# A change to a kernel

A Trainium2 kernel in Tile. Each change is traced through the code before it is run; then its result is given, and at the end why.

## The inputs

From the reference program:

~~~python
D_MODEL = 2048
BATCH = 1
SEQ = 256
DEPTH = 2
GRID_W = 64
CTX_LEN = 256
D_POOL = D_MODEL // 2
D_ATTN = D_MODEL // 2
D_MIX = D_POOL + D_ATTN
POOL_WINDOWS = (2, 4, 8, 16)
N_POOL_GROUPS = len(POOL_WINDOWS)
POOL_GROUP = D_POOL // N_POOL_GROUPS
DIFF_HEAD_DIM = 64
N_DIFF_HEADS = D_ATTN // (2 * DIFF_HEAD_DIM)
V_HEAD_DIM = 2 * DIFF_HEAD_DIM
ROPE_PAIRS = DIFF_HEAD_DIM // 4
ROPE_BASE = 10000.0
Q_BLOCK = 128
EPS = 1e-6
O_POOL_V = 0
O_POOL_G = O_POOL_V + D_POOL
O_Q = O_POOL_G + D_POOL
O_K = O_Q + D_ATTN
O_V = O_K + D_ATTN
O_ATTN_G = O_V + D_ATTN
D_IN = O_ATTN_G + D_ATTN
DEPTH_2 = 1
N_MEM = 256
RET_HEADS = 8
RET_QK_DIM = 128
RET_V_DIM = 256
D_RET_QK = RET_HEADS * RET_QK_DIM
D_RET_V = RET_HEADS * RET_V_DIM
RET_CHUNK = 128
RNN_WIDTH = D_MODEL
RNN_BLOCKS = 16
RNN_BLOCK = RNN_WIDTH // RNN_BLOCKS
RNN_CONV = 4
RG_C = 8.0
XA_HEADS = 4
XA_HEAD_DIM = D_MODEL // XA_HEADS
D_FF = 5632
FFN_CONV = 3
NORM_EPS = 1e-6
GN_EPS = 1e-5
MAX_POS_OFFSET = 1024
def setup_inputs(seed=0):
    out = dict(first_inputs(seed))
    for name, value in second_inputs(seed + 1).items():
        if name != "x":
            out[name + "_2"] = value
    return out
def setup_inputs(seed=0):
    import zlib
    import numpy as np
    out = dict(_drawn_inputs(seed))
    spreads = {}
    factors = {'norm_w': 3.715,
     'pool_scale': 5.678,
     'q_norm_w': 8.0,
     'k_norm_w': 8.0,
     'lambda_q1': 2.942,
     'lambda_q2': 2.676,
     'lambda_k2': 3.469,
     'subln_w': 20.636,
     'norm_mix_w_2': 8.0,
     'ret_gn_w_2': 54.577,
     'rnn_conv_b_2': 51.295,
     'rg_w_a_2': 2.829,
     'rg_b_a_2': 200.0,
     'rg_b_x_2': 64.0,
     'norm_xa_w_2': 37.03,
     'norm_mem_w_2': 36.611,
     'norm_ffn_w_2': 37.057,
     'ffn_conv_b_2': 64.0,
     'final_norm_w_2': 20.086}
    for name, (base, spread) in spreads.items():
        noise = np.random.default_rng([zlib.crc32(name.encode()), seed]).standard_normal(out[name].shape)
        drawn = base * np.exp(spread * noise) if base else spread * noise
        out[name] = __import__('jax').numpy.asarray(drawn.astype(out[name].dtype))
    for name, factor in factors.items():
        out[name] = (out[name] * factor).astype(out[name].dtype)
    return out
~~~

## The kernel

This version passes the check below. Parts that the changes do not touch are left out, as marked.

~~~python
import math
from collections import deque
from contextlib import ExitStack
import numpy as np
import concourse.bass as bass
import concourse.tile as tile
from concourse import mybir
F32 = mybir.dt.float32
F32R = mybir.dt.float32r
I32 = mybir.dt.int32
AF = mybir.ActivationFunctionType
ALU = mybir.AluOpType
PSUM = bass.MemoryType.PSUM
DRAM = bass.MemoryType.DRAM
P = 128
D = 2048
KT = D // P
T = 256
EPS = 1e-6
GN_EPS = 1e-5
RG_C = 8.0
D_FF = 5632
O_POOL_V, O_POOL_G, O_Q, O_K, O_V, O_G = 0, 1024, 2048, 3072, 4096, 5120
POOL_WINDOWS = (2, 4, 8, 16)
RSQRT_MAGIC = 0x5F3759DF
ROUND_MAGIC = 12582912.0
XA_SCALE = 512 ** -0.5
def shape_constants():
    c = {}
    c["c_ident"] = np.eye(P, dtype=np.float32)
    c["c_ones"] = np.ones((P, P), np.float32)
    sel = np.zeros((P, 2), np.float32)
    for g in range(4):
        for j in range(2):
            sel[32 * g + j, j] = 1.0
    c["c_sel"] = sel
    f32 = np.float32
    inv = f32(10000.0) ** (-np.arange(16, dtype=f32) / f32(16))
    t = np.arange(T)
    row, col = (t // 64).astype(f32), (t % 64).astype(f32)
    ar, ac = row[:, None] * inv, col[:, None] * inv
    cs = np.concatenate([np.cos(ar), np.cos(ar), np.cos(ac), np.cos(ac)], 1)
    sn = np.concatenate([-np.sin(ar), np.sin(ar), -np.sin(ac), np.sin(ac)], 1)
    c["c_rope"] = np.stack([cs, sn], 0).astype(f32).reshape(2, 2, P, 64)
    edge = np.zeros((4, 2, 8), np.float32)
    for g, w in enumerate(POOL_WINDOWS):
        h = w // 2
        for i in range(h):
            edge[g, 0, i] = 1.0 / (i + h)
            edge[g, 1, i] = 1.0 / min(w, h + (h - i))
    c["c_edge"] = edge.reshape(64)
    m = np.arange(P)[:, None]
    n = np.arange(2 * P)[None, :]
    dec = np.zeros((8, P, 2 * P), np.float32)
    for h in range(8):
        gamma = 1.0 - 2.0 ** (-5.0 - h)
        dec[h] = np.where(n >= m, gamma ** np.maximum(n - m, 0).astype(np.float64) * P ** -0.5, 0.0)
    c["c_decay"] = dec
    c["c_invf"] = f32(10000.0) ** (-np.arange(0, 64, dtype=f32) * f32(2.0) / f32(P))
    return c
class Side:
    def __init__(self):
        self.q = deque()
    def add(self, gen):
        self.q.append(gen)
    def pump(self, n=1):
        while n > 0 and self.q:
            try:
                next(self.q[0])
                n -= 1
            except StopIteration:
                self.q.popleft()
    def drain(self, gen=None):
        while self.q and (gen is None or gen in self.q):
            self.pump(1)
def build(nc, tc, I, out, stop=None, probe=None):
    with ExitStack() as ctx:
        _build(ctx, nc, tc, I, out, stop, probe)
def _build(ctx, nc, tc, I, out, stop, probe):
    pe, dve, act, pool, sp = nc.tensor, nc.vector, nc.scalar, nc.gpsimd, nc.sync
    NST, NW = 6, 5
    ADA_BUFS = 3
    PRI_E = 300
    cst = ctx.enter_context(tc.tile_pool(name="cst", bufs=1))
    wst = ctx.enter_context(tc.tile_pool(name="wst", bufs=NST))
    wsp = ctx.enter_context(tc.tile_pool(name="wsp", bufs=NW))
    blkp = ctx.enter_context(tc.tile_pool(name="blk", bufs=24))
    s2p = ctx.enter_context(tc.tile_pool(name="s2", bufs=8))
    smp = ctx.enter_context(tc.tile_pool(name="sm", bufs=32))
    accp = ctx.enter_context(tc.tile_pool(name="acc", bufs=4, space=PSUM))
    psp = ctx.enter_context(tc.tile_pool(name="ps", bufs=2, space=PSUM))
    tpp = ctx.enter_context(tc.tile_pool(name="tp", bufs=2, space=PSUM))
    drp = ctx.enter_context(tc.tile_pool(name="dr", bufs=1, space=DRAM))
    def blk(shape, dt=F32):
        return blkp.tile(list(shape), dt, tag="blk", name="blk")
    def s2(shape, dt=F32):
        return s2p.tile(list(shape), dt, tag="s2", name="s2")
    def sm(n):
        if n <= 8:
            return smp.tile([P, n], F32, tag="sm", name="sm")
        return smp.tile([P, n], F32, tag="sml", name="sml", bufs=6)
    def acc(shape=(P, 512)):
        return accp.tile(list(shape), F32, tag="acc", name="acc")
    def ps(shape=(P, 512)):
        return psp.tile(list(shape), F32, tag="ps", name="ps")
    def tp(shape=(P, 512)):
        return tpp.tile(list(shape), F32, tag="tp", name="tp")
    def const(shape, name, dt=F32):
        return cst.tile(list(shape), dt, tag=name, name=name)
    def dram(shape, name):
        return drp.tile(list(shape), F32, tag=name, name=name)
    def mm(o, l, r, start, stop):
        pe.matmul(o, l, r, start=start, stop=stop, skip_group_check=True)
    def tt(o, a, b, op, eng=dve):
        eng.tensor_tensor(out=o, in0=a, in1=b, op=op)
    def stt(o, a, s, b, op0, op1, eng=dve):
        eng.scalar_tensor_tensor(out=o, in0=a, scalar=s, in1=b, op0=op0, op1=op1)
    def ts(o, a, s1, op0, s2_=None, op1=None, eng=dve):
        if op1 is None:
            eng.tensor_scalar(out=o, in0=a, scalar1=s1, scalar2=None, op0=op0)
        else:
            eng.tensor_scalar(out=o, in0=a, scalar1=s1, scalar2=s2_, op0=op0, op1=op1)
    def actf(o, a, f, **kw):
        act.activation(out=o, in_=a, func=f, **kw)
    MUL, ADD, SUB = ALU.mult, ALU.add, ALU.subtract
    def flat2(t):
        names = "abcd"[:len(t.shape) - 1]
        return t.rearrange(f"p {' '.join(names)} -> p ({' '.join(names)})")
    def bc(ap, axis, n):
        u = ap.unsqueeze(axis)
        shape = list(u.shape)
        shape[axis] = n
        return u.to_broadcast(shape)
    def rstd(ss, k, inv_n, eps):
        v, y, t = sm(k), sm(k), sm(k)
        ts(v, ss, inv_n, MUL, eps, ADD)
        ts(y.bitcast(I32), v.bitcast(I32), 1, ALU.logical_shift_right)
        ts(y.bitcast(I32), y.bitcast(I32), -1, MUL, RSQRT_MAGIC, ADD)
        for _ in range(3):
            tt(t, y, y, MUL)
            stt(t, t, -0.5, v, MUL, MUL)
            stt(y, t, 1.5, y, ADD, MUL)
        return y
    units = []
    def w_loads(w, rows, cols):
        n0, res = 0, []
        for c0, n in cols:
            res.append((n0, n, w[rows[0]:rows[1], c0:c0 + n].rearrange("(k p) n -> p k n", p=P)))
            n0 += n
        return res
    def plan_w(key, w, cols, groups=range(4)):
        for u, g in enumerate(groups):
            units.append(("w", (key, u), w_loads(w, (g * 512, (g + 1) * 512), cols)))
    def plan_ada(l, i):
        c, g = divmod(i, 4)
        units.append(("a", ("ada", l, i), w_loads(I["w_ada"][l], (g * 512, (g + 1) * 512), [(c * 512, 512)])))
    class Stream:
        def __init__(self):
            self.pos = self.loaded = self.splitted = 0
            self.st, self.w = {}, {}
        def _loads(self):
            while self.loaded < 2 * len(units):
                j = self.loaded - NST
                if j >= 0 and not (j < self.pos or (units[j // 2][0] == "w" and j < self.splitted)):
                    break
                t = wst.tile([P, 2, 512], F32, tag="st", name="st")
                i, h = divmod(self.loaded, 2)
                for n0, n, src in units[i][2]:
                    sp.dma_start(t[:, :, n0:n0 + n], src[:, 2 * h:2 * h + 2])
                self.st[self.loaded] = t
                self.loaded += 1
        def prefetch(self):
            self._loads()
        def _ahead(self):
            while self.splitted < self.loaded:
                j = self.splitted
                if units[j // 2][0] == "w":
                    if len(self.w) == NW:
                        break
                    st = self.st.pop(j)
                    hi = wsp.tile([P, 2, 512], F32R, tag="hi", name="hi")
                    lo = wsp.tile([P, 2, 512], F32R, tag="lo", name="lo")
                    act.copy(hi, st)
                    tt(lo, st, hi.bitcast(F32), SUB)
                    self.w[j] = (hi, lo)
                self.splitted += 1
                self._loads()
        def half(self, key, h):
            j = self.pos
            assert j % 2 == h and units[j // 2][1] == key, (units[j // 2][1], key)
            self._loads()
            self._ahead()
            self.pos += 1
            return self.st.pop(j) if units[j // 2][0] == "a" else self.w.pop(j)
    W = Stream()
    side = Side()
    heads = Side()
    N_FIRST = 4
    PE_CH = ((0, 8), (0, 9), (0, 10), (0, 11), (1, 0), (1, 1), (1, 2), (1, 3))
    DVE_CH = ((1, 8), (1, 9), (1, 10), (1, 11), (1, 4), (1, 5), (1, 6), (1, 7))
    L0_ada = []
    for pc, dc in zip(PE_CH, DVE_CH):
        for u in range(4):
            L0_ada += [(pc[0], 4 * pc[1] + u), (dc[0], 4 * dc[1] + u)]
    def plan():
        for i in range(N_FIRST):
            plan_ada(0, i)
        for i in range(28):
            c, u = divmod(i, 4)
            g = c % 4
            nm = "xa_w_k_2" if c < 4 else "xa_w_v_2"
            units.append(("w", ((nm, g), u), w_loads(I[nm][0], (u * 512, (u + 1) * 512), [(g * 512, 512)])))
            if i + N_FIRST < 32:
                plan_ada(0, i + N_FIRST)
        for l in range(2):
            a = len(units)
            for hp in range(4):
                plan_w(("qk", l, hp), I["w_in"][l], [(O_Q + hp * 256, 256), (O_K + hp * 256, 256)])
                plan_w(("vg", l, hp), I["w_in"][l], [(O_V + hp * 256, 256), (O_G + hp * 256, 256)])
            for g in range(4):
                plan_w(("pool", l, g), I["w_in"][l], [(O_POOL_V + g * 256, 256), (O_POOL_G + g * 256, 256)])
            for c in range(4):
                plan_w(("wout", l, c), I["w_out"][l], [(c * 512, 512)], (2, 3, 0, 1))
            if l == 0:
                ws = units[a:]
                del units[a:]
                for w, (al, ai) in zip(ws, L0_ada):
                    units.append(w)
                    plan_ada(al, ai)
                plan_w(("xa_w_v_2", 3), I["xa_w_v_2"][0], [(3 * 512, 512)])
        w2 = I["w_in_2"][0]
        for p_ in range(4):
            plan_w(("rqk", p_), w2, [(p_ * 256, 256), (1024 + p_ * 256, 256)])
            plan_w(("rv", p_), w2, [(2048 + p_ * 512, 512)])
            plan_w(("rg", p_), w2, [(4096 + p_ * 512, 512)])
        for c in range(4):
            plan_w(("xr", c), w2, [(6144 + c * 512, 512)])
            plan_w(("yr", c), w2, [(8192 + c * 512, 512)])
            plan_w(("ga", c), w2, [(10240 + c * 512, 512)])
            plan_w(("pret", c), I["w_proj_ret_2"][0], [(c * 512, 512)])
        for c in range(4):
            plan_w(("gb", c), w2, [(12288 + c * 512, 512)])
            plan_w(("prnn", c), I["w_proj_rnn_2"][0], [(c * 512, 512)])
        for c in range(4):
            plan_w(("mix", c), I["w_mix_out_2"][0], [(c * 512, 512)])
        for c in range(4):
            plan_w(("xq", c), I["xa_w_q_2"][0], [(c * 512, 512)])
        for c in range(4):
            plan_w(("xo", c), I["xa_w_o_2"][0], [(c * 512, 512)])
        for h0, h1 in FFN_HALVES:
            for j in range(h0 // 2, h1 // 2):
                plan_w(("up", j), I["ffn_w_up_2"][0], [(j * 256, 256), (D_FF + j * 256, 256)])
            for c in range(4):
                plan_w(("down", h0, c), I["ffn_w_down_2"][0], [(c * 512, 512)], range(h0 // 4, h1 // 4))
    FFN_HALVES = ((0, 24), (24, 44))
    plan()
    def gemm(key, nu, outs, acts, kts, hook):
        for u in range(nu):
            first, last = u == 0, u == nu - 1
            for h in range(2):
                whi, wlo = W.half((key, u), h)
                for mode, o, tk, wc, fb in outs:
                    for j in range(2):
                        ah, al = acts(kts[4 * u + 2 * h + j])
                        ah, al = ah[:, tk], al[:, tk]
                        wh, wl = whi[:, j, wc], wlo[:, j, wc]
                        if mode == "A":
                            seq = ((ah, wh), (ah, wl), (al, wh))
                        else:
                            seq = ((wh, ah), (wh, al), (wl, ah))
                        e = h + j
                        for n, (l, r) in enumerate(seq):
                            mm(o, l, r, first and e == 0 and n == 0 and fb, last and e == 2 and n == 2)
                hook(u, h)
    sl = slice
    def outs_B(banks, tk, wcol0=0, n=None):
        res, i = [], 0
        for b in banks:
            for j in range(b.shape[1]):
                res.append(("B", b[:, j], tk, sl(wcol0 + i * P, wcol0 + (i + 1) * P), j == 0))
                i += 1
        return res
    XALL = sl(0, T)
    ident = const([P, P], "ident")
    identr = const([P, P], "identr", F32R)
    ones = const([P, P], "ones")
    selt = const([P, 2], "sel")
    edge = const([P, 64], "edge")
    sp.dma_start(ident, I["c_ident"])
    act.copy(identr, ident)
    cs = const([P, 2 * KT + 30], "cs")
    pool.memset(cs, 0.0)
    vrows = [
        ("c", I["c"].rearrange("o (k p) -> (o k) p", p=P)),
        ("c_ctx", I["c_ctx"].rearrange("(k p) -> k p", p=P)),
        ("norm_mem", I["norm_mem_w_2"].rearrange("o (k p) -> (o k) p", p=P)),
        ("gn", I["ret_gn_w_2"].rearrange("o (k p) -> (o k) p", p=P)),
        ("norm_w", I["norm_w"].rearrange("l (k p) -> (l k) p", p=P)),
        ("b_ada", I["b_ada"].rearrange("l (k p) -> (l k) p", p=P)),
        ("pool_scale", I["pool_scale"].rearrange("l (k p) -> (l k) p", p=P)),
        ("subln", I["subln_w"]),
        ("cw", I["rnn_conv_w_2"][0].rearrange("j (k p) -> (j k) p", p=P)),
        ("cb", I["rnn_conv_b_2"].rearrange("o (k p) -> (o k) p", p=P)),
        ("ba", I["rg_b_a_2"].rearrange("o (k p) -> (o k) p", p=P)),
        ("bx", I["rg_b_x_2"].rearrange("o (k p) -> (o k) p", p=P)),
        ("lam", I["rg_lambda_2"].rearrange("o (k p) -> (o k) p", p=P)),
        ("norm_mix", I["norm_mix_w_2"].rearrange("o (k p) -> (o k) p", p=P)),
        ("norm_xa", I["norm_xa_w_2"].rearrange("o (k p) -> (o k) p", p=P)),
        ("norm_ffn", I["norm_ffn_w_2"].rearrange("o (k p) -> (o k) p", p=P)),
        ("fw", I["ffn_conv_w_2"][0].rearrange("j (k p) -> (j k) p", p=P)),
        ("fb", I["ffn_conv_b_2"].rearrange("o (k p) -> (o k) p", p=P)),
    ]
    voff, tot = {}, 0
    for nm, ap in vrows:
        voff[nm] = tot
        tot += ap.shape[0]
    ngr = (tot + P - 1) // P
    vcol = const([P, ngr * P], "vcol")
    def vc(nm, i, n=1):
        return vcol[:, voff[nm] + i:voff[nm] + i + n]
    def load_rows(g, vr):
        pos = 0
        for nm, ap in vrows:
            r, n = 0, ap.shape[0]
            while r < n:
                o = pos % P
                k = min(n - r, P - o)
                if pos // P == g:
                    (pool if g else (sp if nm in ("c", "c_ctx") else act)).dma_start(vr[o:o + k], ap[r:r + k])
                pos += k
                r += k
    def load_vectors():
        for g in range(ngr):
            rows = min(P, tot - g * P)
            if g:
                vr = s2([P, P])
                load_rows(g, vr)
            else:
                vr = vr0
            t = tp([P, P])
            pe.transpose(t[:, :rows], vr[:rows], ident[:rows, :rows])
            act.copy(vcol[:, g * P:g * P + rows], t[:, :rows])
            yield
    mods = [const([P, 48, 2], f"mod{l}") for l in range(2)]
    Acoef = [const([P, KT, 2], f"Ac{l}") for l in range(2)]
    ada_acc = {}
    def ada_unit(l, i):
        c, g = divmod(i, 4)
        st = [W.half(("ada", l, i), h) for h in range(2)]
        if (l, c) in DVE_CH:
            nj = 1 if l == 1 and c >= 8 else 2
            if g == 0:
                ada_acc[1] = [s2p.tile([P, 512], F32, tag="ada", name="ada", bufs=ADA_BUFS) for _ in range(nj)]
            for j in range(4):
                for n, t in enumerate(ada_acc[1]):
                    w, sc = st[j // 2][:, j % 2], cs[:, 2 * (4 * g + j) + n:2 * (4 * g + j) + n + 1]
                    if g == 0 and j == 0:
                        ts(t, w, sc, MUL)
                    else:
                        stt(t, w, sc, t, MUL, ADD)
            if g == 3:
                side.add(ada_fin(l, c, ada_acc[1]))
            return
        b = tp()
        for j in range(4):
            k = 2 * (4 * g + j)
            mm(b[32 * j:32 * j + 32], cs[:, k:k + 32], st[j // 2][:, j % 2], True, True)
        if g == 0:
            ada_acc[0] = s2p.tile([P, 512], F32, tag="ada", name="ada", bufs=ADA_BUFS)
            act.copy(ada_acc[0], b)
        else:
            tt(ada_acc[0], ada_acc[0], b, ADD)
        if g == 3:
            side.add(ada_fin(l, c, ada_acc[0]))
    def ada_fin(l, c, a):
        yield
        b = tp([P, 4, 2])
        nj = 2
        if isinstance(a, list):
            nj = len(a)
            for n in range(4):
                for j, t in enumerate(a):
                    mm(b[:, n, j:j + 1], t[:, n * P:(n + 1) * P], ones[:, 0:1], True, True)
        else:
            for n in range(4):
                mm(b[:, n], a[:, n * P:(n + 1) * P], selt, True, True)
        tt(mods[l][:, 4 * c:4 * c + 4, 0:nj], b[:, :, 0:nj], bc(vc("b_ada", 48 * l + 4 * c, 4), 2, nj), ADD)
        if c in (4, 5, 6, 7):
            k = 4 * (c - 4)
            stt(Acoef[l][:, k:k + 4], mods[l][:, 4 * c:4 * c + 4], 1.0,
                bc(vc("norm_w", 16 * l + k, 4), 2, 2), ADD, MUL)
    def bcast_free(r, nt, dst):
        dg = s2([P, nt, P])
        for t in range(nt):
            ts(dg[:, t], ident, r[:, t:t + 1], MUL)
        b = tp([P, nt * P])
        for t in range(nt):
            mm(b[:, t * P:(t + 1) * P], ones, dg[:, t], True, True)
        act.copy(dst, b)
    def token_sums(ssacc, nt):
        b = tp([P, nt])
        for t in range(nt):
            mm(b[:, t:t + 1], ssacc[:, t * P:(t + 1) * P], ones[:, 0:1], True, True)
        return b
    XT = dram([KT // 2, P, 2, 512], "XT")
    KTD = dram([KT // 2, P, 2, T], "KTD")
    VD = dram([2, P, D], "VD")
    MEMD = dram([KT // 2, P, 2, T], "MEMD")
    def token_loads(srcs, half):
        res = []
        for s in srcs:
            t = blk([P, 1024])
            act.dma_start(t, s[:, half * 1024:(half + 1) * 1024])
            res.append(t)
        return res
    def tok_tiles(a):
        return [a[0, t * P:(t + 1) * P] for t in range(2)]
# ... lines 418 to 452 left out
    def pair_acts(lst):
        return lambda k: (lst[k // 2][:, k % 2, 0], lst[k // 2][:, k % 2, 1])
    xT = [None] * 8
    def x_prep():
        srcs = tok_tiles(I["ctx"]) + tok_tiles(I["x"])
        ss = sm(8)
        for half in range(2):
# ... lines 460 to 497 left out
        def hook(u, h):
            side.pump(1)
            if h:
                if i[0] < 32:
                    ada_unit(0, i[0])
                    i[0] += 1
                if i[0] == 20:
                    side.drain()
                    layer_tables(0)
# ... lines 507 to 516 left out
    def mem_v(g, am, hook):
        banks = [acc() for _ in range(2)]
        outs = [("A", banks[t], sl(t * P, (t + 1) * P), sl(0, 512), True) for t in range(2)]
        gemm(("xa_w_v_2", g), 4, outs, am, range(KT), hook)
        for t, b in enumerate(banks):
            o = s2([P, 512])
            actf(o, b, AF.Copy, scale=rmem[:, t:t + 1])
            last_dma[0] = pool.dma_start(VD[t, :, g * 512:(g + 1) * 512], o)
    last_dma = [None]
    def mem_reload(k2):
        u = s2([P, 2, T])
        pool.dma_start(u, MEMD[k2])
        a = blk([P, 2, 2, T], F32R)
        act.copy(a[:, :, 0], u)
        tt(a[:, :, 1], u, a[:, :, 0].bitcast(F32), SUB)
        mem_acts[k2] = a
    lamt = const([P, 2], "lam")
    CW = const([P, 2, 2, 64], "CW")
    SW = const([P, 2, 2, 64], "SW")
    WQK = const([P, 2, 64], "WQK")
# ... lines 537 to 539 left out
    def lam_init(l):
        return 0.8 - 0.6 * math.exp(-0.3 * l)
# ... lines 542 to 566 left out
    def seg(j):
        return sl(0, T) if j == 1 else sl(T, 2 * T)
    def make_h(l, k, xk):
        u = s2([P, 512])
        a = blk([P, 2, 512], F32R)
        for j in (1, 0):
            s_ = seg(j)
            B = mods[l][:, k, j:j + 1]
            stt(u[:, s_], xk[:, s_], Acoef[l][:, k, j:j + 1], rbm[:, s_], MUL, MUL)
            actf(a[:, 0, s_], u[:, s_], AF.Identity, bias=B)
            stt(a[:, 1, s_], u[:, s_], B, a[:, 0, s_].bitcast(F32), ADD, SUB)
        return a
    class Layer:
        pass
    def layer(l, hT):
        full = l == 0
        M = dram([KT, P, 512], "M0") if full else dram([KT // 2, P, 2, T], "M1")
# ... lines 584 to 586 left out
        def hook(u, h):
            if full and h:
                ada_unit(*L0_ada[nada[0]])
                nada[0] += 1
            heads.pump(1)
            side.pump(1)
        tg = sl(0, 512) if full else sl(T, 512)
        KTS = list(range(KT))
        def qk_chunk(hp):
# ... lines 596 to 613 left out
            for t in order:
                w = 512 if full or t >= 2 else T
                g = w // 64
                raw[t] = s2p.tile([P, w], F32, tag="raw", name="raw", bufs=4)
# ... lines 618 to 697 left out
        def merged_out(k, src):
            if full:
                pool.dma_start(M[k], src)
            else:
                pool.dma_start(M[k // 2, :, k % 2], src)
        def attn(hp):
            qts = (0, 1, 2, 3) if full else (2, 3)
            nq = len(qts)
            jobs = [(hh, i) for hh in range(2) for i in range(nq)]
            stt_ = {}
# ... lines 708 to 732 left out
            def Tr(hh, i):
                a, nk = stt_[hh, i]
                b = tp([P, nk, P])
                for k in range(nk):
                    pe.transpose(b[:, k], a[:, k * P:(k + 1) * P], ident)
                aT = s2([P, nk, P])
                act.copy(aT, b)
                stt_[hh, i] = (aT, nk)
            o4, so = {}, {}
            def AV(hh, i):
                aT, nk = stt_.pop((hh, i))
                if i == 0:
                    o4[hh], so[hh] = s2([P, nq, P]), sm(nq)
                b = tp([P, P])
                for k in range(nk):
                    mm(b, aT[:, k], vS[hp][:, k, hh * P:(hh + 1) * P], k == 0, k == nk - 1)
                dve.tensor_copy(o4[hh][:, i], b)
                actf(b, b, AF.Square, accum_out=so[hh][:, i:i + 1])
            def fin1(hh):
                r = rstd(so[hh], nq, 1.0 / P, EPS)
                tt(o4[hh], o4[hh], bc(r, 2, P), MUL)
            def fin2(hh):
                b = tp([P, nq * P])
                for i in range(nq):
                    pe.transpose(b[:, i * P:(i + 1) * P], o4[hh][:, i], ident)
                m = s2([P, nq * P])
                stt(m, b, subl[:, l:l + 1], gS[hp][:, hh], MUL, MUL)
                merged_out(8 + 2 * hp + hh, m)
            late = deque()
            n = len(jobs)
            for s_ in range(n + 4):
                if s_ < n:
# ... lines 765 to 864 left out
        def last_hook(u, h):
            hook(u, h)
            if h and u < 3:
                heads.drain()
                side.drain()
                msplit(order[u])
# ... lines 871 to 877 left out
        def late():
            msplit(order[3])
            yield
# ... lines 881 to 900 left out
            def hk(u, h):
                hook(u, h)
                if u == 2 and h:
                    side.drain(lt)
                if full and c == 3 and h and u < 2:
                    for k2 in range(4 * u, 4 * u + 4):
                        mem_reload(k2)
# ... lines 908 to 926 left out
    def square_sum(x, first):
        if first:
            actf(ssacc, x, AF.Square)
        else:
            q = s2([P, 512])
            actf(q, x, AF.Square)
            tt(ssacc, ssacc, q, ADD, pool)
# ... lines 934 to 951 left out
    def norm_gen():
        s_ = s2([P, T])
        tt(s_, ssacc[:, 0:T], ssacc[:, T:], ADD)
        yield
        r = rstd(token_sums(s_, 2), 2, 1.0 / D, EPS)
        dve.tensor_copy(rcol, r)
        yield
        bcast_free(rcol, 2, rbm[:, 0:T])
        yield
# ... lines 961 to 963 left out
    R = [dram([KT // 2, P, 2, T], f"R{i}") for i in range(4)]
# ... lines 965 to 981 left out
    def x_rstd():
        r = rstd(token_sums(ssacc, 4), 4, 1.0 / D, EPS)
        yield
        bcast_free(r, 4, rbm)
# ... lines 986 to 1002 left out
    def hook_s(u, h):
        side.pump(1)
    hact = pair_acts(hw)
    rb = rbm[:, 0:T]
    KTS = range(KT)
    def evac_rb(banks, dst):
        for i, b in enumerate(banks):
            tt(dst[:, 2 * i:2 * i + 2], b, bc(rb, 1, 2), MUL)
    def rotary_tables(dst):
        pi_ = smp.tile([P, 2], I32, tag="posi", name="posi", bufs=1)
# ... lines 1013 to 1056 left out
        def hk(u, h):
            side.pump(1)
            if p_ == 0 and u == 2:
                side.drain(ng)
# ... lines 1061 to 1137 left out
    def split(a, o):
        act.copy(a[:, :, 0], o)
        tt(a[:, :, 1], o, a[:, :, 0].bitcast(F32), SUB)
# ... lines 1141 to 1148 left out
    def lru_table():
        lam = vc("lam", 0, KT)
        z, d, q, a_ = (smp.tile([P, KT], F32, tag=f"lt{i}", name="lt", bufs=1) for i in range(4))
# ... lines 1152 to 1167 left out
    RN = dram([KT // 2, P, 2, T], "RN")
    MT = dram([KT // 2, P, 2, T], "MT")
# ... lines 1170 to 1253 left out
    def rnn_split(ks):
        for k in ks:
            t = s2([P, 2, T])
            pool.dma_start(t, RN[k])
            a = blk([P, 2, 2, T], F32R)
            split(a, t)
            rnn_acts.append(a)
            yield
# ... lines 1262 to 1279 left out
    def resid_gemm(key, acts, src, dst, nw, out_acts, after=None):
        for c in range(4):
            xin = [s2([P, 2, T]) for _ in range(2)]
            for i, t in enumerate(xin):
                pool.dma_start(t, R[src][2 * c + i])
            banks = [acc((P, 2, T)) for _ in range(2)]
            gemm((key, c), 4, outs_B(banks, XALL), acts, KTS, hook_s)
            resid_evac(c, banks, xin, None, dst, nw, out_acts)
            if after:
                after(c)
# ... lines 1290 to 1307 left out
        def hk(u, h):
            side.pump(1)
            if hd == 0 and u == 2:
                side.drain(ng)
# ... lines 1312 to 1382 left out
        def hk(u, h):
            side.pump(1)
            if j == 0 and u == 2:
                side.drain(ng)
# ... lines 1387 to 1444 left out
_INS = [
    "x", "c", "ctx", "c_ctx", "norm_w", "w_ada", "b_ada", "w_in", "pool_w", "pool_scale", "q_norm_w", "k_norm_w",
    "lambda_q1", "lambda_k1", "lambda_q2", "lambda_k2", "subln_w", "w_out", "mem_2", "positions_2",
    "norm_mix_w_2", "w_in_2", "ret_gn_w_2", "rnn_conv_w_2", "rnn_conv_b_2", "rg_w_a_2", "rg_b_a_2", "rg_w_x_2",
# ... lines 1449 to 1452 left out
def kernel(**inputs):
# ... lines 1454 to 1456 left out
    arrays, I = {}, {}
    given = {n: np.ascontiguousarray(inputs[n]) for n in _INS}
    given.update(shape_constants())
    for name, a in given.items():
        arrays[f"in_{name}_dram"] = a
        I[name] = nc.dram_tensor(f"in_{name}_dram", a.shape, mybir.dt.from_np(a.dtype), kind="ExternalInput").ap()
    o = nc.dram_tensor("out_0_dram", (1, T, D), F32, kind="ExternalOutput").ap()
# ... lines 1464 to 1468 left out
~~~

## The check

Each version is built for the chip and then run in the instruction-level simulator with its race detector on. The run must end, and the outputs must be finite and agree with the reference within bounds. A version can fail by a data race, a semaphore race, a deadlock, NaN or inf, wrong values, a read of memory that it has not written, or a refusal by the build. The simulator fills memory that was never written with NaN and refuses most reads of bytes that still belong to an earlier tile. Tile gives a tile its slot at its first write; tiles of one tag take their slots in the order in which the code first writes them, while other ready work may be reordered; a deadlock over slots is found when the kernel is built.

## Change 1, to the kernel above

~~~diff
--- before.py
+++ after.py
@@ -79,13 +79,13 @@
 def _build(ctx, nc, tc, I, out, stop, probe):
     pe, dve, act, pool, sp = nc.tensor, nc.vector, nc.scalar, nc.gpsimd, nc.sync
     NST, NW = 6, 5
-    ADA_BUFS = 3
+    ADA_BUFS = 2
     PRI_E = 300
     cst = ctx.enter_context(tc.tile_pool(name="cst", bufs=1))
     wst = ctx.enter_context(tc.tile_pool(name="wst", bufs=NST))
     wsp = ctx.enter_context(tc.tile_pool(name="wsp", bufs=NW))
     blkp = ctx.enter_context(tc.tile_pool(name="blk", bufs=24))
-    s2p = ctx.enter_context(tc.tile_pool(name="s2", bufs=8))
+    s2p = ctx.enter_context(tc.tile_pool(name="s2", bufs=9))
     smp = ctx.enter_context(tc.tile_pool(name="sm", bufs=32))
     accp = ctx.enter_context(tc.tile_pool(name="acc", bufs=4, space=PSUM))
     psp = ctx.enter_context(tc.tile_pool(name="ps", bufs=2, space=PSUM))
~~~

### Trace

1. The hunk, line by line.
 - `ADA_BUFS = 3` becomes 2: tag "ada" of pool `s2p`, SBUF tiles `[P, 512]` F32, used by both branches of `ada_unit`.
 - `bufs=8` becomes `bufs=9` on `s2p`: the pool default, used by tag "s2". Tags "ada" and "raw" pass their own `bufs`.
 - No index, PSUM tag or semaphore is written differently.

2. Does it still fit? An "ada" slot is 512 x 4 = 2048 bytes per partition. The widest printed "s2" tile is 512 F32, also 2048 bytes. One slot leaves and one enters, so the net growth over the printed tiles is 0 bytes. Any other default-`bufs` tag in omitted lines cannot be counted here.

3. Does one more "s2" slot remove an ordering? Tile generates waits per tile and slot, so a ninth slot only lets a first write happen earlier. No line reads an "s2" buffer through an older name. Closed by `s2p.tile(list(shape), dt, tag="s2", name="s2")`, which yields a fresh tile each time.

4. How many "ada" tiles live at once during startup? `ada_unit(0, i)` for i = 0..31 covers layer 0, c = 0..7. None of those pairs is in `DVE_CH`, so each chunk takes one tile through `ada_acc[0]`. One chunk accumulates while the previous chunk's `ada_fin` is pending: two slots suffice for that.

5. The first half of layer 0: `L0_ada` interleaves (pc, u), (dc, u) for u = 0..3, eight entries per pair.
 - Entry 0 is (0,8) g=0: one tile.
 - Entry 1 is (1,8) g=0: `nj = 1 if l == 1 and c >= 8 else 2` gives 1, so one tile.
 - Two are live, which is exactly two slots. Entry 8, (0,9) g=0, needs the slot of (0,8), whose last adder is entry 6. Entry 6's accumulate does not depend on entry 8, and the queued `ada_fin` can release it.
 Pairs 0 to 3, entries 0 to 31, show no shortage by count.

6. The middle: pair 4 is (1,0) with (1,4), entries 32 to 39, run beside the "pool" units (64 w units: 32 qk/vg, 16 pool, 16 wout).
 - Entry 32, (1,0) g=0: `ada_acc[0] = s2p.tile(...)`, first written by `act.copy(ada_acc[0], b)`. Slot 1.
 - Entry 33, (1,4) g=0: c = 4, so nj = 2. `ts(t, w, sc, MUL)` for n=0 takes slot 2, and for n=1 needs a third slot, which does not exist.

7. Can either holder be released without that third write? Slot 1 is freed only after entry 38, (1,0) g=3, does `tt(ada_acc[0], ada_acc[0], b, ADD)` and `ada_fin` reads it. Slot 2 is freed only after entry 39 and its `ada_fin`. Both are later in the code, but data alone does not tie entry 38 to the blocked `ts`. So the question is whether reordering could run entries 34, 36 and 38 first.

8. Test against the weight ring: tag "st" has `NST = 6`, and each ada unit has two halves, each one "st" tile. First writes of "st" follow code order. The n=1 accumulator reads every half: `w = st[j // 2][:, j % 2]`.
 - Entry 33's two "st" tiles stay held, since their n=1 reads cannot run: 2 of 6.
 - Entry 34's tiles can be loaded, consumed on TensorE and released.
 - Entry 35, (1,4) g=1: `stt(t, w, sc, t, MUL, ADD)` for n=1 chains on the unwritten tile: 4 of 6 held.
 - Entry 36 passes through the last two slots.
 - Entry 37, g=2, holds those two: 6 of 6.
 - The next w unit's loads, and entry 38's after it, have no slot.
 Entry 38 therefore never gets its weights, slot 1 is never freed, the n=1 `ts` never starts, and the six "st" tiles are never released. The cycle closes even with the most generous reordering. In plain program order VectorE stops earlier, at the n=1 `ts` itself.

9. Could slot 1 be unoccupied because (1,0) is first written later? Code order writes (1,0) first (entry 32), then n=0, then n=1, and same-tag first writes keep that order. The cycle stands.

10. Remaining places: pairs 5 to 7, (1,1)/(1,5) onward, have the same three-tile demand but come later. The scheduling is done when the kernel is built, so no value is computed wrongly and no unordered access arises before the stall.

11. Weighing: the space exchange and ninth "s2" slot reveal no fault. The three simultaneous "ada" accumulators against two slots form a closed wait on every schedule. The expected outcome is a slot deadlock reported at build time, at entry 33 of `L0_ada`.

Verdict before the run: it deadlocks (chance of passing: 3 in 100).

### Result

The version deadlocked.

~~~text
DeadlockException: Deadlock detected!
Tile ada_1186 (needed by I-1187, InstTensorCopy from kernel.py::370) is waiting for a slot of tag 'ada' (without tag= or offset=, a tile's tag is its name) of pool 's2' (bufs=2); all of that tag's slots are held by ada_410, ada_787.
Tile tp_1320 (needed by I-1321, InstMatmult from kernel.py::113) is waiting for a slot of tag 'tp' (without tag= or offset=, a tile's tag is its name) of pool 'tp' (bufs=2); all of that tag's slots are held by tp_1181, tp_1280.
Tile st_1426 (needed by I-1427, InstDMACopy from kernel.py::169) is waiting for a slot of tag 'st' (without tag= or offset=, a tile's tag is its name) of pool 'wst' (bufs=6); all of that tag's slots are held by st_1190, st_1192, st_1288, st_1290, st_1370, st_1372.
If the tiles on a line above must be live at the same time, raise bufs= for their tag or give some of them another tag.
  line 1464, in kernel: with tile.TileContext(nc, schedule_with_timeline_sim=True) as tc:
~~~

## Trying a fix

The first line names `ada_1186`, wanted by an InstTensorCopy: the PE branch's `act.copy(ada_acc[0], b)`. With `ada_410` and `ada_787` holding both slots, this is likely startup chunk 3, where step 4 counted two live tiles. `ada_fin` is only queued in the FIFO `side`, so chunk 1's reader likely comes later in code. The blocked copy keeps `tp_1181`; `tp_1280` fills "tp", so `tp_1320`'s matmul and the queued reader get no bank. The six named "st" tiles follow. `ADA_BUFS = 2` set it off. Steps 6 to 8's three accumulators remain a second site. A third tile must be live without a third "ada" slot: every third accumulator takes the added "s2" slot. An early `ada_fin` might read `vcol` unwritten; raising `ADA_BUFS` would cost 2048 bytes.

~~~diff
--- before.py
+++ after.py
@@ -345,4 +345,10 @@
     Acoef = [const([P, KT, 2], f"Ac{l}") for l in range(2)]
     ada_acc = {}
+    ada_n = [0]
+    def ada_tile():
+        ada_n[0] += 1
+        if ada_n[0] % 3 == 0:
+            return s2([P, 512])
+        return s2p.tile([P, 512], F32, tag="ada", name="ada", bufs=ADA_BUFS)
     def ada_unit(l, i):
         c, g = divmod(i, 4)
@@ -351,5 +357,5 @@
             nj = 1 if l == 1 and c >= 8 else 2
             if g == 0:
-                ada_acc[1] = [s2p.tile([P, 512], F32, tag="ada", name="ada", bufs=ADA_BUFS) for _ in range(nj)]
+                ada_acc[1] = [ada_tile() for _ in range(nj)]
             for j in range(4):
                 for n, t in enumerate(ada_acc[1]):
@@ -367,5 +373,5 @@
             mm(b[32 * j:32 * j + 32], cs[:, k:k + 32], st[j // 2][:, j % 2], True, True)
         if g == 0:
-            ada_acc[0] = s2p.tile([P, 512], F32, tag="ada", name="ada", bufs=ADA_BUFS)
+            ada_acc[0] = ada_tile()
             act.copy(ada_acc[0], b)
         else:
~~~

Any three consecutive accumulators now use two "ada" slots and one "s2" slot. Finishers are queued in allocation order, so the live set should fit the same window as three "ada" slots, covering startup and the pairs with `nj` = 2. Bytes stay unchanged. The long-held "s2" tile leaves eight slots, the original number. The new risk is "s2" first-write order, now including these accumulators; writes in code order should still proceed. Chance of passing: 86 in 100.

The patched version passed the check.

The pass confirms that room for a third accumulator removes the deadlock, and that nine "s2" slots build; the patched version was not run on a chip. It does not prove the startup order, guessed from left-out lines, nor the two call sites separately. The patch cures the deadlock; it adds every third accumulator to the first-write order of tag "s2". It gives up the ninth "s2" slot while an accumulator occupies it. Both printed allocations of "ada" tiles are covered.

## Why change 1 failed

By the checker's description, a tile takes its slot at its first write, and tiles of one tag are first written in code order. A deferred reader that needs a bank of "tp" therefore cannot pass the banks in front of it, whose readers wait for an "ada" slot. Before the change, `ADA_BUFS = 3` gave the waiting chunk its tile, so those banks drained. The messages do not say what `tp_1280` and `tp_1320` hold; that they are a later bank of the same chunk and the bank of a deferred reader or of work queued ahead of it is inferred. The added "s2" slot is no cause.

On a chip. The build stops while the instructions are being ordered, so no program exists and nothing reaches a chip.

The trace in hindsight. The deadlock is confirmed, but at another place: step 11's "at entry 33 of `L0_ada`" is false; the stop is at I-1187, likely the copy of a startup chunk. Step 4 decided it wrongly: "two slots suffice for that" is false, since three "ada" tiles were wanted at once; it took `ada_fin` as promptly emitted, though the startup code around the hook is partly left out.

Step 5 guesses the same promptness for pairs 0 to 3; that was not run with two places.

Steps 6 to 9 count a second shortage correctly: (1,0) takes one tile and (1,4) two, three against two. The failing version never showed that point. The patched version still has this demand and meets it with two "ada" slots and one of "s2". Its pass agrees with step 2 on space and, with the race detector on, shows no fault from step 3's ninth "s2" slot as used there.

To carry over. When a tag's `bufs` is cut, count its live tiles up to the point where the deferred reader is emitted, and check whether that reader, or work that it depends on, needs a slot of another tag already held by work waiting on the first.
